# A change to a kernel

A Trainium2 kernel in raw Bass. Each change is traced through the code before it is run; then its result is given, and at the end why.

## The inputs

From the reference program:

~~~python
D_MODEL = 1024
BATCH = 1
SEQ = 256
DEPTH = 1
MEM_LEN = 256
EPS = 1e-6
S5_WIDTH = 512
S5_GROUP = 16
S5_GROUPS = S5_WIDTH // S5_GROUP
S5_STATE = 64
SGU_WIDTH = 1024
SGU_HEADS = 8
SGU_HEAD_DIM = SGU_WIDTH // SGU_HEADS
CHUNK = 128
XATTN_HEADS = 4
XATTN_HEAD_DIM = D_MODEL // XATTN_HEADS
D_FF = ((8 * D_MODEL // 3 + 255) // 256) * 256
OFF_U = S5_WIDTH
OFF_V = OFF_U + SGU_WIDTH
OFF_GA = OFF_V + SGU_WIDTH
OFF_GB = OFF_GA + D_MODEL
IN_COLS = OFF_GB + D_MODEL
DEPTH_2 = 2
HEAD_DIM = 64
NA_HEADS = 8
NA_WIDTH = NA_HEADS * HEAD_DIM
GRID_W = 64
NA_KH_MAX = 8
NA_KW = 16
NA_QCOLS = 16
NA_KCOLS = NA_QCOLS + NA_KW
SW_HEADS = 8
SW_KV_HEADS = 2
SW_GROUP = SW_HEADS // SW_KV_HEADS
SW_WIDTH = SW_HEADS * HEAD_DIM
SW_KV_WIDTH = SW_KV_HEADS * HEAD_DIM
SW_WINDOW = 128
SW_BLOCK = 128
ROT_DIM = HEAD_DIM // 4
ROPE_THETA = 500000.0
OFF_QNA = NA_WIDTH
OFF_KNA = 2 * NA_WIDTH
OFF_VNA = 3 * NA_WIDTH
OFF_QSW = OFF_VNA + SW_WIDTH
OFF_KSW = OFF_QSW + SW_KV_WIDTH
def setup_inputs(seed=0):
    out = dict(first_inputs(seed))
    for name, value in second_inputs(seed + 1).items():
        if name != "x":
            out[name + "_2"] = value
    return out
def setup_inputs(seed=0):
    import zlib
    import numpy as np
    out = dict(_drawn_inputs(seed))
    spreads = {}
    factors = {'mix_norm_g': 4.813,
     's5_lam_re': 64.0,
     's5_lam_im': 25.248,
     's5_log_step': 28.939,
     's5_b_re': 40.496,
     's5_b_im': 40.928,
     's5_c_re': 40.96,
     's5_c_im': 40.208,
     'sgu_ln_g': 8.0,
     'sgu_ln_b': 8.0,
     'sgu_bias': 7.67,
     'xattn_norm_g': 8.0,
     'mem_norm_g': 8.0,
     'ffn_norm_g': 4.039,
     'final_norm_g': 2.759,
     'emb_ln_g_2': 2.87,
     'emb_ln_b_2': 2.811,
     'b_gate_2': 8.0,
     'na_rpb_2': 8.0,
     'sw_sink_2': 8.0,
     'w_branch_na_2': 3.361,
     'w_branch_sw_2': 4.879,
     'w_out_2': 2.759}
    for name, (base, spread) in spreads.items():
        noise = np.random.default_rng([zlib.crc32(name.encode()), seed]).standard_normal(out[name].shape)
        drawn = base * np.exp(spread * noise) if base else spread * noise
        out[name] = __import__('jax').numpy.asarray(drawn.astype(out[name].dtype))
    for name, factor in factors.items():
        out[name] = (out[name] * factor).astype(out[name].dtype)
    return out
~~~

## The kernel

This version passes the check below. Parts that the changes do not touch are left out, as marked.

~~~python
from contextlib import ExitStack
import numpy as np
import concourse.bass as bass
from concourse import mybir
P = 128
TOK = 256
TB = TOK // P
D = 1024
KD = D // P
SLOTS = 7
CHUNK_F = 2048
BANKS = 8
# ... lines 13 to 48 left out
def ffn_chunks(name):
    return [("k2" if part == "down" else "k8", f"{name}_{part}", s) for part, s in FF_ORDER]
def moe_chunks(e):
    out = []
    for part, step in moe_order():
        kind, name = ("k2", "moe_down") if part == "down" else ("k8", "moe_" + part)
        out.append((kind, name, e * MOE_PER + step))
    return out
def moe_order():
    out = []
    for s in range(MOE_PER):
        out += [("gate", s), ("up", s)]
        if s >= 2:
            out.append(("down", s - 2))
    return out + [("down", MOE_PER - 2), ("down", MOE_PER - 1)]
MOE_ORDER = moe_order()
MOE_N = {c: n for n, c in enumerate(MOE_ORDER)}
MOE_FREED = [n + 2 if part == "gate" else n + 1 for n, (part, s) in enumerate(MOE_ORDER)]
LAST = MOE_PER - 1
SCATTER_AT = (3, 6)
PICK_AT = 8
GATHER_AT = LAST - 1
def plan_chunks():
    c = [("k8", "w_in", i) for i in (2, 3, 4, 5, 0, 1) + tuple(range(6, 18))]
    c += [("k8", "w_k", i) for i in range(4)] + [("k8", "w_v", i) for i in range(4)]
    c += [("k8", "w_proj_b", i) for i in range(2)] + [("k4", "s5_w_glu", 0)]
    c += [("k8", "w_proj_b", i) for i in range(2, 4)] + [("k4", "w_proj_a", i) for i in range(2)]
    c += [("k8", w, i) for w in ("w_out", "w_q", "w_xo") for i in range(4)]
    c += ffn_chunks("ffn")
    for layer in range(2):
        c += [("k8", f"w_in_{layer}", i) for i in range(17)]
        c += [("k4", f"w_na_{layer}", i) for i in range(2)] + [("k4", f"w_sw_{layer}", i) for i in range(2)]
        c += [("k8", f"w_out_{layer}", i) for i in range(4)]
        if layer == 0:
            c += ffn_chunks("dense")
    for e in range(MOE_E):
        c += moe_chunks(e)
    return c
def split_plan():
    out = [(("k8", "w_proj_b", i), ("pb", i)) for i in range(2)] + [(("k4", "s5_w_glu", 0), ("glu", 1))]
    out += [(("k8", "w_proj_b", i), ("pb", i)) for i in range(2, 4)]
    out += [(("k4", "w_proj_a", i), ("pa", 2 * i + 1)) for i in range(2)]
    out += [((("k8", "w_" + n, i)), (n, i)) for n in ("out", "q", "xo") for i in range(4)]
    for m in range(2):
        units = [(f"projb{m}", i) for i in range(5)] + [(f"{n}{m}", i) for n in ("qk", "ga") for i in range(4)]
        units += [(f"gb{m}", 2 * i + 1) for i in range(4)]
        out += [(("k8", f"w_in_{m}", i), unit) for i, unit in enumerate(units)]
        out += [(("k8", f"w_out_{m}", i), (f"out{m}", i) if i < 2 else (f"last{m}", TB - 1)) for i in range(4)]
    return out
def bu_block(u):
    return 8 * (u // 4) + u % 4
def plan_units():
    u = []
    def add(name, n):
        u.extend((name, i) for i in range(n))
    add("t_x", 4)
    u += [("zv", 0), ("x_row", 0)] + [("zv", i) for i in range(1, 4)]
    add("t_mem", 4)
    u.append(("xa", 0))
    add("t_b", 8)
    u.append(("xa", 1))
    add("bu", BLK // 2)
    add("kmat", 1)
    add("zu", 4)
    add("ga", 4)
    add("gb", 4)
    add("k", 4)
    u += [("v", 0), ("v", 1)]
    add("sgu", 4)
    u += [("v", 2), ("v", 3)]
    add("y", 4)
    add("pb", 2)
    add("glu", 2)
    u += [("pb", 2), ("pb", 3)]
    add("pa", 4)
    turned_units(u, "out", "t_xattn")
    u += [("q", 0), ("t_xattn", 3)]
    u += [("q", 1), ("q", 2), ("x_s", 0), ("x_s", 1), ("q", 3)]
    u += [("x_t", 0), ("x_s", 2), ("x_t", 1), ("x_s", 3), ("x_o", 0), ("x_o", 1)]
    u += [("x_t", 2), ("x_t", 3), ("x_o", 2), ("x_o", 3)]
# ... lines 129 to 135 stand in the diff
        add(f"t_sw{m}", 3)
        u += [(f"at{m}_s", 0), (f"at{m}_s", 1), (f"ga{m}", 3)]
        pair_units(u, f"at{m}", f"gb{m}", f"bna{m}")
        add(f"bsw{m}", 4)
# ... lines 140 to 146 stand in the diff
        elif m == 1:
            u += [("t_mid1", i) for i in range(2, 4)] + [("idle", 2)]
    u += [("idle", 3), ("pos", 0), ("idle", 4)]
    return u
def turned_units(u, name, turned):
    for i in range(4):
        u.append((name, i))
        if i >= 1:
            u.append((turned, i - 1))
def pair_units(u, name, gate, after):
    for j in range(PAIR_N + 1):
        if j + 1 < PAIR_N:
            u += [(name + "_s", 2 * j + 2), (name + "_s", 2 * j + 3)]
        if j >= 1:
            u += [(name + "_t", 2 * j - 2), (name + "_t", 2 * j - 1)]
        if 0 <= j < PAIR_N:
            u.append((gate, j))
        if j == PAIR_N:
            u += [(after, 0), (after, 1)]
        if j >= 1:
            u.append((name + "_o", j - 1))
    u += [(after, 2), (after, 3)]
CHUNKS = plan_chunks()
CHUNK_AT = {c: n for n, c in enumerate(CHUNKS)}
UNITS = plan_units()
SPLIT = split_plan()
SPLIT_AT = {c: n for n, (c, _) in enumerate(SPLIT)}
BORROWED = {SPLIT_AT[("k8", f"w_in_{m}", 2)]: (m + 1) * FF_STEPS for m in range(2)}
FIRST_OUT = SPLIT_AT[("k8", "w_out", 0)]
LENT = [SPLIT_AT[("k8", f"w_out_{m}", 3)] for m in range(2)]
assert FF_ORDER.index(("up", FF_STEPS - 1)) % SPLITS == 0
WP_EARLY = (FF_ORDER.index(("gate", FF_STEPS - 2)), FF_ORDER.index(("down", FF_STEPS - 3)),
            FF_ORDER.index(("down", FF_STEPS - 2)))
XF_USES = ["out", "t_xattn", "x_o", "t_ffn", "t_in0", "out0", "t_mid0", "t_in1", "out1"]
UNIT_AT = {u: n for n, u in enumerate(UNITS)}
MOE_C0 = CHUNK_AT[("k8", "moe_gate", 0)]
assert len(CHUNKS) % SLOTS == 0 and MOE_C0 % SLOTS == 0 and MOE_CHUNKS % SLOTS == 0
assert len(CHUNK_AT) == len(CHUNKS) and len(UNIT_AT) == len(UNITS)
def build(nc, a, out):
    with ExitStack() as ctx:
        def sb(name, shape, dt=F32):
            return ctx.enter_context(nc.sbuf_tensor(name, shape, dt))
        def sem(name):
            return ctx.enter_context(nc.semaphore(name))
        ring = sb("ring", [P, SLOTS, CHUNK_F])
        h = sb("h", [P, TB, D])
        ident = sb("ident", [P, P])
        gains = sb("gains", [P, 4, KD])
        s5d = sb("s5d", [P, 4])
        bgate = sb("bgate", [P, 2, 16])
        sink = sb("sink", [P, 2, 8])
        st = sb("st", [P, TB, 2, 6])
        mv = sb("mv", [P, TB, 2])
        ve = sb("ve", [P, TB])
        sd = sb("sd", [P, TB])
        rstd = sb("rstd", [P, TB])
        msq = sb("msq", [P, TB])
        warm = sb("warm", [P, 1])
        ysums = sb("ysums", [P, TB, 2])
        ymean = sb("ymean", [P, TB])
        ysq = sb("ysq", [P, TB])
        x_rstd = sb("x_rstd", [P, TB])
        lam_a = sb("lam_a", [P, 2, 2, BLK])
        scan_t = sb("scan_t", [P, 3, 2, BLK])
        kmat = sb("kmat", [P, 2, 4, 32])
        mx = sb("mx", [P, 2, 2 * TB])
        negm = sb("negm", [P, 2, 2 * TB])
        ssum = sb("ssum", [P, 2, 2 * TB])
        rsum = sb("rsum", [P, 2, 2 * TB])
        q_scale = sb("q_scale", [P, 2, TB])
        esink = sb("esink", [P, 2, 2 * TB])
        rt = sb("rt", [P, 12, TB, 8])
        ones = sb("ones", [P, P])
        pass_pos = sb("pass_pos", [P, TB, PASSES])
        pass_w = sb("pass_w", [P, TB, PASSES])
        over = sb("over", [P, 4, PASSES - MOE_E, 8])
        table = sb("table", [P, 8], I32)
        silu = sb("silu", [P, 512])
        psum = ctx.enter_context(nc.psum_tensor("psum", [P, BANKS, BF], F32))
        with ExitStack() as early:
# ... lines 227 to 321 left out
        swmask = big[:, 15360:15872].rearrange("p (b m) -> p b m", b=TB)
        rope = big[:, 15872:15904].rearrange("p (b c f) -> p b c f", b=TB, c=2)
        wr = big[:, 15904:15968].rearrange("p (k e) -> p k e", e=8)
        before = big[:, 15968:16096]
# ... lines 326 to 340 left out
        loads = {n: sem("ld_" + n) for n in (
            "x0", "x1", "mem", "ident", "gains", "prm", "b", "lnv", "sgu", "sbias", "s5d", "cw", "bgate", "sink",
            "nab", "bc0", "ln1", "ln2", "consts")}
# ... lines 344 to 432 left out
        def bank(u):
            return psum[:, UNIT_AT[u] % BANKS, :]
        def open_unit(pe, u):
            n = UNIT_AT[u]
            if n >= BANKS:
                pe.wait_ge(bank_free[n % BANKS], n // BANKS)
        def close_unit(last, u):
            last.then_inc(bank_full[UNIT_AT[u] % BANKS], 1)
# ... lines 441 to 443 left out
        def free_unit(last, u):
            last.then_inc(bank_free[UNIT_AT[u] % BANKS], 1)
# ... lines 446 to 499 left out
        def _(sp):
            for b in range(TB):
                sp.dma_start(h[:, b, :], a["x"][0, b * P:(b + 1) * P, :]).then_inc(loads[f"x{b}"], 16)
            for j in range(SLOTS):
                if j == 1:
                    sp.wait_ge(loads["x1"], 16)
# ... lines 506 to 533 left out
        def _(pool):
# ... lines 535 to 538 left out
            for slot, n in ((0, 0), (2, 1), (3, 2)):
                pool.dma_start(bc[:, slot, :], a["bc"][n:n + 1, :].to_broadcast([P, D])).then_inc(loads["bc0"], 16)
            pool.dma_start(swmask, a["sw_mask"]).then_inc(loads["consts"], 16)
            pool.dma_start(rope, a["rope"]).then_inc(loads["consts"], 16)
            pool.dma_start(wr, a["router"]).then_inc(loads["consts"], 16)
            pool.dma_start(before, a["before"]).then_inc(loads["consts"], 16)
            pool.dma_start(iota, a["iota"]).then_inc(loads["consts"], 16)
            def norm_load(m, which, used):
                pool.wait_ge(xn_ready, used)
                for n in range(2):
                    at = 3 + 4 * m + 2 * which + n
                    pool.dma_start(bc[:, 2 * which + n, :], a["bc"][at:at + 1, :].to_broadcast([P, D])
                                   ).then_inc(loads[("ln1", "ln2")[which]], 16)
            pool.wait_ge(xn_ready, 2)
            pool.dma_start(nabias, a["na_bias"][0]).then_inc(loads["nab"], 16)
# ... lines 554 to 557 left out
            pool.dma_start(nabias, a["na_bias"][1]).then_inc(loads["nab"], 16)
            norm_load(1, 1, 6)
        @block.tensor
        def _(pe):
# ... lines 562 to 569 left out
            def transposes(u0, src, n_units=4):
                for u in range(n_units):
                    open_unit(pe, (u0, u))
                    for j in range(2):
                        for b in range(TB):
                            last = nc.tensor.transpose(
                                bank((u0, u))[:, (2 * j + b) * P:(2 * j + b + 1) * P],
                                src[:, b, (2 * u + j) * P:(2 * u + j + 1) * P], ident[:, :])
                    close_unit(last, (u0, u))
            def block_transposes(u0, src, b):
                for half in range(2):
                    u = (u0, 2 * b + half)
                    open_unit(pe, u)
                    for k in range(4):
                        last = nc.tensor.transpose(bank(u)[:, k * P:(k + 1) * P],
                                                   src[:, b, (4 * half + k) * P:(4 * half + k + 1) * P], ident[:, :])
                    close_unit(last, u)
            def normed_transposes(u0, b, n):
                for half in range(2):
                    pe.wait_ge(xn_ready if half else xn_half, n + 1)
                    u = (u0, 2 * b + half)
                    open_unit(pe, u)
                    for k in range(4):
                        last = nc.tensor.transpose(bank(u)[:, k * P:(k + 1) * P],
                                                   h[:, b, (4 * half + k) * P:(4 * half + k + 1) * P], ident[:, :])
                    close_unit(last, u)
            def form_a(unit, chunk, act_T):
                open_unit(pe, unit)
# ... lines 598 to 604 left out
                close_unit(last, unit)
            def form_a4(name, chunk, act_T, u0):
                w = weights(chunk)
                for u in range(2):
                    open_unit(pe, (name, u0 + u))
# ... lines 610 to 617 left out
                    close_unit(last, (name, u0 + u))
            def form_b(unit, chunk, act_T, turned=None):
                open_unit(pe, unit)
# ... lines 621 to 630 left out
                close_unit(last, unit)
# ... lines 632 to 635 left out
            def split_a(unit, chunk, tiles=(0, 1), x_h=xf_h, x_l=xf_l):
                if 0 in tiles:
                    open_unit(pe, unit)
# ... lines 639 to 646 left out
                if 1 in tiles:
                    close_unit(last, unit)
            def split_a4(name, chunk, x_h, x_l, u0):
                wh, wl = split_chunk(chunk)
                for u in range(2):
                    open_unit(pe, (name, u0 + u))
# ... lines 653 to 660 left out
                    close_unit(last, (name, u0 + u))
            def split_half(unit, chunk, j):
                open_unit(pe, unit)
# ... lines 664 to 670 left out
                close_unit(last, unit)
# ... lines 672 to 687 left out
            def split_b(unit, chunk):
                open_unit(pe, unit)
                for b in range(TB):
                    last = split_b_block(unit, chunk, b, b)
                close_unit(last, unit)
            def turn(unit, added):
                u = unit[1]
                evacuated(pe, (added, u))
                open_unit(pe, unit)
                for j in range(2):
                    for b in range(TB):
                        last = nc.tensor.transpose(bank(unit)[:, (2 * j + b) * P:(2 * j + b + 1) * P],
                                                   h[:, b, (2 * u + j) * P:(2 * u + j + 1) * P], ident[:, :])
                close_unit(last, unit)
            def turned_b(name, turned, x_h, x_l):
                for i in range(1 if name == "out" else 0, 4):
                    open_unit(pe, (name, i))
# ... lines 705 to 709 left out
                    close_unit(last, (name, i))
# ... lines 711 to 726 left out
            def first_b(unit, chunk, split0):
                open_unit(pe, unit)
# ... lines 729 to 740 left out
                close_unit(last, unit)
            def x_scores(i):
                u = ("x_s", i)
                evacuated(pe, ("q", i))
                open_unit(pe, u)
# ... lines 746 to 749 left out
                close_unit(last, u)
            def x_transposes(i):
                u = ("x_t", i)
                pe.wait_ge(prob_ready, head0["x"] + i + 1)
                open_unit(pe, u)
                for m in range(TB):
                    for b in range(TB):
                        last = nc.tensor.transpose(bank(u)[:, (2 * m + b) * P:(2 * m + b + 1) * P],
                                                   prob[:, i % 2, b, m * P:(m + 1) * P], ident[:, :])
                close_unit(last, u)
            def x_values(i):
                u = ("x_o", i)
                evacuated(pe, ("x_t", i))
                open_unit(pe, u)
# ... lines 764 to 768 left out
                close_unit(last, u)
            def pair_attention(name, q_of, k_of, v_of, turned, last_gate, gate_half, early):
                g0 = head0[name]
                for j in range(-1, PAIR_N + 1):
                    if j == 0:
                        last_gate()
                    if j + 1 < PAIR_N:
# ... lines 776 to 778 left out
                        for i in heads:
                            open_unit(pe, (name + "_s", i))
                        for b in range(TB):
                            for i in heads:
# ... lines 783 to 785 left out
                                if b == TB - 1:
                                    close_unit(last, (name + "_s", i))
                    if j >= 1:
                        g = g0 + j - 1
                        pe.wait_ge(prob_ready, g + 1)
                        for hd in range(2):
                            u = (name + "_t", 2 * j - 2 + hd)
                            open_unit(pe, u)
                            for m in range(TB):
                                for b in range(TB):
                                    last = nc.tensor.transpose(
                                        bank(u)[:, (2 * m + b) * P:(2 * m + b + 1) * P],
                                        att[(j - 1) % 2][:, 2 * hd + b, m * P:(m + 1) * P], ident[:, :])
                            close_unit(last, u)
# ... lines 800 to 803 left out
                    if j >= 1:
# ... lines 805 to 807 left out
                        open_unit(pe, u)
# ... lines 809 to 813 left out
                        close_unit(last, u)
# ... lines 815 to 884 left out
            def ffn(name, next_unit, raw=False):
# ... lines 886 to 888 left out
                for n, (part, s) in enumerate(FF_ORDER):
                    if raw and n == 0:
                        first_gate(name)
                        pe.wait_ge(rwide_ready, 1)
                        for b in range(TB):
                            last = nc.tensor.matmul(psum[:, acc_bank(name, 0, 0), b * P:(b + 1) * P], rwide[:, b, :],
                                                    ident[:, :], start=True, stop=True)
# ... lines 896 to 910 left out
            for _ in range(9):
                nc.tensor.matmul(bank(("zv", 0))[:, 0:P], ones[:, :], ones[:, :], start=True, stop=True)
            pe.wait_ge(loads["ident"], 16)
            for b in range(TB):
                pe.wait_ge(loads[f"x{b}"], 16)
                block_transposes("t_x", h, b)
            for _ in range(8):
# ... lines 918 to 920 left out
            open_unit(pe, ("x_row", 0))
            for b in range(TB):
                last = nc.tensor.matmul(bank(("x_row", 0))[:, b * P:(b + 1) * P], x_wide[:, b, :], ident[:, :],
                                        start=True, stop=True)
            close_unit(last, ("x_row", 0))
# ... lines 926 to 932 left out
            for u in range(8):
                open_unit(pe, ("t_b", u))
                for j in range(4):
                    n = 4 * (u % 4) + j
                    last = nc.tensor.transpose(bank(("t_b", u))[:, j * P:(j + 1) * P],
                                               b_wide_f[u // 4][:, n * P:(n + 1) * P], ident[:, :])
                close_unit(last, ("t_b", u))
# ... lines 940 to 942 left out
            for u0 in range(0, BLK // 2, 4):
                group = range(u0, u0 + 4)
                for u in group:
                    open_unit(pe, ("bu", u))
                for j in range(2):
                    for r in range(2):
                        for n in (1, 0):
                            for u in group:
# ... lines 951 to 959 left out
                                if j == r == 1 and n == 0:
                                    close_unit(last, ("bu", u))
            pe.wait_ge(cneg_ready, 1)
            open_unit(pe, ("kmat", 0))
# ... lines 964 to 970 left out
            close_unit(last, ("kmat", 0))
# ... lines 972 to 978 left out
            for i in range(4):
                form_a(("k", i), ("k8", "w_k", i), memT)
            for i in range(2):
                form_b(("v", i), ("k8", "w_v", i), memT)
            pe.wait_ge(zvn_ready, 1)
            pe.wait_ge(loads["sgu"], 16)
            pe.wait_ge(ones_ready, 1)
            for u in range(4):
                open_unit(pe, ("sgu", u))
                for j in range(2):
                    hd = 2 * u + j
                    for b in range(TB):
                        last = nc.tensor.matmul(bank(("sgu", u))[:, j * TOK + b * P:j * TOK + (b + 1) * P],
                                                zv[:, b, hd * P:(hd + 1) * P], sguT[:, hd, :], start=True, stop=True)
                close_unit(last, ("sgu", u))
            for i in range(2, 4):
                form_b(("v", i), ("k8", "w_v", i), memT)
            evacuated(pe, ("kmat", 0))
            for q in range(4):
                open_unit(pe, ("y", q))
                out = [[bank(("y", q))[32 * i:32 * i + 32, odd * SCAN:(odd + 1) * SCAN] for odd in range(2)]
                       for i in range(4)]
                for odd in range(2):
                    for i in range(4):
                        rows = slice(32 * i, 32 * i + 32)
                        nc.tensor.matmul(out[i][odd], kmat[rows, odd, q, :], uT[rows, q, odd::2],
                                         start=(odd == 0), stop=False, skip_group_check=True)
                for r in range(2):
                    if q == 0:
                        pe.wait_ge(first_turned, r + 1)
                    else:
                        pe.wait_ge(states_turned[r], q)
                    for odd in range(2):
                        for i in range(4):
                            fwd, bwd = 4 * q + i, PAIRS + 4 * q + i
                            same, at = (fwd, y_state(q, r, 0, i)) if odd else (bwd, y_state(q, r, 1, i)[:, ::-1])
                            nc.tensor.matmul(out[i][odd], cw[:, r, same, :], at, start=False, stop=False,
                                             skip_group_check=True)
                        for i in range(4):
                            fwd, bwd = 4 * q + i, PAIRS + 4 * q + i
                            if odd:
                                last = nc.tensor.matmul(out[i][1][:, 0:SCAN - 1], cw_lam[:, r, bwd, :],
                                                        y_state(q, r, 1, i)[:, SCAN - 2::-1], start=False,
                                                        stop=(r == 1), skip_group_check=True)
                            else:
                                last = nc.tensor.matmul(out[i][0][:, 1:SCAN], cw_lam[:, r, fwd, :],
                                                        y_state(q, r, 0, i)[:, 0:SCAN - 1], start=False,
                                                        stop=(r == 1), skip_group_check=True)
                close_unit(last, ("y", q))
            pe.wait_ge(zu_split, 1)
            for i in range(2):
                split_a(("pb", i), ("k8", "w_proj_b", i), x_h=zu_h, x_l=zu_l)
            pe.wait_ge(yg_split, 1)
            split_a4("glu", ("k4", "s5_w_glu", 0), yg_h, yg_l, 0)
            for i in range(2, 4):
                split_a(("pb", i), ("k8", "w_proj_b", i), x_h=zu_h, x_l=zu_l)
            pe.wait_ge(ya_split, 2)
            for c in range(2):
                split_a4("pa", ("k4", "w_proj_a", c), ya_h, ya_l, 2 * c)
            first_b(("out", 0), ("k8", "w_out", 0), 0)
            turned_b("out", "t_xattn", xf_h, xf_l)
            evacuated(pe, ("t_xattn", 2))
            open_unit(pe, ("q", 0))
            close_unit(first_a(bank(("q", 0)), split_chunk(("k8", "w_q", 0)), xq_h, xq_l, "t_xattn", "out",
                               lambda last: release(last, ("k8", "w_q", 0))), ("q", 0))
            for i in (1, 2):
                split_a(("q", i), ("k8", "w_q", i), x_h=xq_h, x_l=xq_l)
            x_scores(0)
            x_scores(1)
            split_a(("q", 3), ("k8", "w_q", 3), x_h=xq_h, x_l=xq_l)
            x_transposes(0)
            x_scores(2)
            x_transposes(1)
            x_scores(3)
            x_values(0)
            x_values(1)
            x_transposes(2)
            x_transposes(3)
            x_values(2)
            x_values(3)
# ... lines 1059 to 1070 stand in the diff
                    last = split_b_block((f"projb{m}", i), ("k8", f"w_in_{m}", i), b, b,
                                         turned=f"t_in{m}" if i == 0 else None,
                                         halfway=second_block if (b, i) == (0, 1) else None)
                    if b == TB - 1:
                        close_unit(last, (f"projb{m}", i))
                for i in range(2, 5):
                    split_b((f"projb{m}", i), ("k8", f"w_in_{m}", i))
                for i in range(4):
                    split_a((f"qk{m}", i), ("k8", f"w_in_{m}", 5 + i))
                for i in range(3):
                    split_a((f"ga{m}", i), ("k8", f"w_in_{m}", 9 + i))
                pe.wait_ge(qk_roped, m + 1)
                for u in range(3):
                    open_unit(pe, (f"t_sw{m}", u))
                    for j in range(2 if u < 2 else 1):
                        for b in range(TB):
                            last = nc.tensor.transpose(
                                bank((f"t_sw{m}", u))[:, (2 * j + b) * P:(2 * j + b + 1) * P],
                                qk_t[:, b, (2 * u + j) * P:(2 * u + j + 1) * P], ident[:, :])
                    close_unit(last, (f"t_sw{m}", u))
                def last_gate():
                    split_a((f"ga{m}", 3), ("k8", f"w_in_{m}", 12))
                def half_gate(j):
                    split_half((f"gb{m}", j), ("k8", f"w_in_{m}", 13 + j // 2), j % 2)
                def first_branch():
                    evacuated(pe, (f"at{m}_o", 3))
                    form_a4(f"bna{m}", ("k4", f"w_na_{m}", 0), onT, 0)
                evacuated(pe, (f"qk{m}", 3))
                pair_attention(f"at{m}",
                               lambda i: (qnT if i < 8 else qsT)[64 * (i % 2):64 * (i % 2) + 64, i % 8 // 2, :],
                               lambda i: (knT[64 * (i % 2):64 * (i % 2) + 64, i // 2, :] if i < 8 else
                                          ksT[64 * (i % 2):64 * (i % 2) + 64, :]),
                               lambda i, mb: (v_na[:, mb, i * 64:(i + 1) * 64] if i < 8 else
                                              v_sw[:, mb, (i % 2) * 64:(i % 2) * 64 + 64]),
                               (f"t_sw{m}", 2), last_gate, half_gate, first_branch)
                form_a4(f"bna{m}", ("k4", f"w_na_{m}", 1), onT, 2)
                evacuated(pe, (f"at{m}_o", PAIR_N - 1))
                for c in range(2):
                    form_a4(f"bsw{m}", ("k4", f"w_sw_{m}", c), osT, 2 * c)
                first_b((f"out{m}", 0), ("k8", f"w_out_{m}", 0), 4 * (m + 1))
                split_b((f"out{m}", 1), ("k8", f"w_out_{m}", 1))
                for b in range(TB):
                    open_unit(pe, (f"last{m}", b))
                    for i in range(2):
                        last = split_b_block((f"last{m}", b), ("k8", f"w_out_{m}", 2 + i), b, i)
                    close_unit(last, (f"last{m}", b))
# ... lines 1117 to 1136 stand in the diff
                    if k % 4 == 0:
                        evacuated(pe, ("t_mid1", 2 * b + k // 4))
                    last = nc.tensor.matmul(bank(("router", 0))[:, b * 8:(b + 1) * 8], xT[:, k, b * P:(b + 1) * P],
                                            wr[:, k, :], start=(k == 0), stop=(k == KD - 1))
# ... lines 1141 to 1147 stand in the diff
            both = mask[:, :, :].rearrange("p b e -> p (b e)")
            nc.tensor.matmul(pos[:, 0:16], before_r[:, :], both, start=True, stop=False, skip_group_check=True)
            nc.tensor.matmul(pos[:, 8:16], ones_r[:, :], mask[:, 0, :], start=False, stop=True, skip_group_check=True)
# ... lines 1151 to 1157 stand in the diff
                    if k == 4:
                        pe.wait_ge(h_split, 2)
                    for b in range(TB):
                        for part in (h_h, h_l):
                            last = nc.tensor.matmul(psum[:, 6 + k // 4, (k % 4) * P:(k % 4 + 1) * P],
                                                    part[:, b, k * P:(k + 1) * P], pick[:, b, :],
                                                    start=(b == 0 and part is h_h), stop=(b == 1 and part is h_l))
                            if k == b == 0 and part is h_h:
                                last.then_inc(scattered, 2 * TB)
                    if k == 3:
                        last.then_inc(gathered_half, 1)
                last.then_inc(gathered, 1)
            def pick_rows():
                for b in range(TB):
                    for part in (h_h, h_l):
                        for c in range(2):
                            last = nc.tensor.matmul(psum[:, 6 + c, :], pick[:, b, :], part[:, b, c * 512:(c + 1) * 512],
                                                    start=(b == 0 and part is h_h), stop=(b == 1 and part is h_l),
                                                    skip_group_check=True)
                last.then_inc(rows_picked, 1)
            def turn_rows(n):
                pe.wait_ge(rows_moved, n)
                for k in range(KD):
                    last = nc.tensor.transpose(psum[:, 6 + k // 4, (k % 4) * P:(k % 4 + 1) * P],
                                               picked_rows[:, k * P:(k + 1) * P], ident[:, :])
                last.then_inc(gathered, 1)
            def transpose_pick():
                for b in range(TB):
                    last = nc.tensor.transpose(psum[:, 2 + PICK_AT % 2, b * P:(b + 1) * P], pick[:, b, :].bitcast(F32), ident[:, :])
                last.then_inc(pickT_full, 1)
            def scatter_half(b, c, bank_n):
                nc.tensor.matmul(psum[:, bank_n, :], pickT[:, b, :], o_h[:, c, :], start=True, stop=False)
                nc.tensor.matmul(psum[:, bank_n, :], pickT[:, b, :], o_l[:, c, :],
                                 start=False, stop=True).then_inc(scattered, 1)
            def scatter(p, b, banks):
                for c in range(2):
                    scatter_half(b, c, banks[c])
            f0 = ff0["moe"]
            def split_pair(p, part, s, k):
                n = MOE_N[(part, s)]
                pe.wait_ge(w_split, p * MOE_CHUNKS + (n + 1))
                return [w[:, n % SPLITS, :].rearrange("p (k c) -> p k c", k=k) for w in (w_h, w_l)]
            def half_product(p, half, s, first):
                wh, wl = split_pair(p, ("gate", "up")[half], s, 4)
                out = psum[:, s % 2, :]
                if first and s == 0:
                    pe.wait_ge(xe_high if half else xe_half_high, 1)
                    for i in range(4):
                        k = 4 * half + i
                        last = nc.tensor.matmul(out, xe_h[:, k, :], wh[:, i, :], start=(k == 0), stop=False)
                        if i == 0:
                            last.then_inc(w_used, 1)
                        nc.tensor.matmul(out, xe_h[:, k, :], wl[:, i, :], start=False, stop=False)
                    pe.wait_ge(xe_split if half else xe_half_low, 1)
                    for i in range(4):
                        k = 4 * half + i
                        last = nc.tensor.matmul(out, xe_l[:, k, :], wh[:, i, :], start=False, stop=(k == KD - 1))
                    if half == 1:
                        last.then_inc(u_full, 1)
                    return
                for i in range(4):
                    k = 4 * half + i
                    first = nc.tensor.matmul(out, xe_h[:, k, :], wh[:, i, :], start=(k == 0), stop=False)
                    if i == 0:
                        first.then_inc(w_used, 1)
                    nc.tensor.matmul(out, xe_h[:, k, :], wl[:, i, :], start=False, stop=False)
                    last = nc.tensor.matmul(out, xe_l[:, k, :], wh[:, i, :], start=False, stop=(k == KD - 1))
                if half == 1:
                    last.then_inc(u_full, 1)
            def transpose_h(p, s):
                pe.wait_ge(hT_ready, p * MOE_PER + (f0 + s + 1))
                for k in range(2):
                    last = nc.tensor.transpose(psum[:, 2 + s % 2, k * P:(k + 1) * P],
                                               e_h[:, s % 2, k * P:(k + 1) * P], ident[:, :])
                last.then_inc(hT_full, 1)
            def expert_down(p, s):
                pe.wait_ge(hT_moved, p * MOE_PER + (s + 1))
                wh, wl = split_pair(p, "down", s, 2)
                for k in range(2):
                    for n, (x, w) in enumerate(((eT_h, wh), (eT_h, wl), (eT_l, wh))):
# ... lines 1238 to 1312 left out
        def _(act):
            def load(dst, src, name):
                act.dma_start(dst, src).then_inc(loads[name], 16)
            load(ident[:, :], a["ident"], "ident")
# ... lines 1317 to 1330 left out
            def copy_T_block(u0, dst, b):
                for u in (2 * b, 2 * b + 1):
                    take_unit(act, (u0, u))
                    free_unit(nc.scalar.activation(quarter(dst, u), in_fours(bank((u0, u))), ACT.Copy), (u0, u))
            def copy_T(u0, dst, gain=None):
                for u in range(4):
# ... lines 1337 to 1345 left out
                    free_unit(last, (u0, u))
            def out_of(u, dst, func):
                take_unit(act, u)
                free_unit(nc.scalar.activation(dst, halves(bank(u)), func), u)
# ... lines 1350 to 1361 left out
            def pair_attention(name, dst_of, sink_of, last_gate, gate_half):
                g0 = head0[name]
                for j in range(-1, PAIR_N + 1):
                    if j >= 1:
                        for hd in range(2):
# ... lines 1367 to 1369 left out
                            free_unit(last, u)
# ... lines 1371 to 1387 left out
                    if j >= 1:
                        u = (name + "_o", j - 1)
                        take_unit(act, u)
                        free_unit(nc.scalar.activation(dst_of(j - 1), bank(u)[:, 0:TOK], ACT.Copy, scale=0.5), u)
# ... lines 1392 to 1399 left out
            def high_part(p, n):
# ... lines 1401 to 1404 left out
                src, high, _ = moe_parts(n, w_h, w_l)
# ... lines 1406 to 1465 left out
            act.wait_ge(loads["gains"], 16)
            for b in range(TB):
# ... lines 1468 to 1472 left out
                free_unit(last, u)
# ... lines 1474 to 1479 left out
            def move_zv(i):
# ... lines 1481 to 1485 left out
                free_unit(last, u)
# ... lines 1487 to 1501 left out
            for u in range(8):
# ... lines 1503 to 1506 left out
                free_unit(last, ("t_b", u))
# ... lines 1508 to 1511 left out
            for u in range(0, BLK // 2, 2):
# ... lines 1513 to 1515 left out
                free_unit(last, ("bu", u))
# ... lines 1517 to 1519 left out
            free_unit(last, ("kmat", 0))
            act.dma_start(big[:, 8192:9216], a["sgu_bias"].to_broadcast([P, D])).then_inc(loads["sbias"], 16)
# ... lines 1522 to 1553 left out
            for _ in range(2):
# ... lines 1555 to 1560 left out
            for _ in range(3):
                wp_part()
            for i in range(2):
                take_unit(act, ("glu", i))
                last = nc.scalar.activation(yaT[:, 2 * i:2 * i + 2, :], halves(bank(("glu", i))), ACT.Sigmoid)
                free_unit(last, ("glu", i))
# ... lines 1567 to 1570 left out
            for _ in range(3):
# ... lines 1572 to 1612 left out
            act.wait_ge(loads["bgate"], 16)
            nc.scalar.activation(bgate[:, :, :], bgate[:, :, :], ACT.Copy, scale=0.5).then_inc(bgate_halved, 1)
            act.wait_ge(bgate_halved, 1)
            for m in range(2):
                for b in range(TB):
# ... lines 1618 to 1622 left out
                    copy_xf_block(f"t_in{m}", b)
                for i in range(2):
                    if i == 1:
                        wp_part()
                    out_of((f"projb{m}", i), v_na[:, :, i * 256:(i + 1) * 256], ACT.Copy)
                for i in range(2):
                    wp_part()
                    out_of((f"projb{m}", 2 + i), qk_t[:, :, i * 256:(i + 1) * 256], ACT.Copy)
                u = (f"projb{m}", 4)
# ... lines 1632 to 1635 left out
                free_unit(last, u)
                for i in range(2):
# ... lines 1638 to 1640 left out
                    free_unit(nc.scalar.activation(qnT[:, 2 * i:2 * i + 2, :], halves(bank(u)), ACT.Copy,
# ... lines 1642 to 1645 left out
                def gate(i):
# ... lines 1647 to 1651 left out
                    free_unit(last, (f"ga{m}", i))
# ... lines 1653 to 1655 left out
                for u in range(3):
# ... lines 1657 to 1662 left out
                    free_unit(last, (f"t_sw{m}", u))
# ... lines 1664 to 1666 left out
                def gate_b(j):
                    u = (f"gb{m}", j)
                    take_unit(act, u)
                    free_unit(nc.scalar.activation(gbT[:, j, :], bank(u)[:, 0:TOK], ACT.Tanh,
# ... lines 1671 to 1674 left out
                for _ in range(2):
                    wp_part()
                load_sqrt()
                if m == 0:
                    for n in range(SPLITS - 1):
                        wf_part("dense", n)
                    for b in range(TB):
                        std_block(b)
                        copy_xf_block("t_mid0", b)
# ... lines 1684 to 1766 left out
        def _(dve):
# ... lines 1768 to 1831 left out
            def residual(unit, i, alpha=None):
# ... lines 1833 to 1838 left out
                free_unit(last, unit)
# ... lines 1840 to 1845 left out
            def x_norm(i):
                dve.wait_ge(exp_ready, head0["x"] + i + 1)
                link(V.reciprocal(rsum[:, i % 2, 0:TB], ssum[:, i % 2, 0:TB]))
                for b in range(TB):
                    last = V.tensor_scalar(prob[:, i % 2, b, :], prob[:, i % 2, b, :], rsum[:, i % 2, b:b + 1], None,
                                           ALU.mult)
                    if b == 0:
                        free_unit(last, ("x_s", i))
# ... lines 1854 to 1856 left out
            def pair_attention(name, bias_of, sink_of):
                g0 = head0[name]
                for i in range(PAIR_N):
# ... lines 1860 to 1862 left out
                    for hd in range(2):
# ... lines 1864 to 1872 left out
                        free_unit(last, u)
# ... lines 1874 to 1898 left out
            def xf_rest_of(unit, use, i, x_h, x_l, gain=None):
# ... lines 1900 to 1909 left out
                free_unit(last, unit)
# ... lines 1911 to 1917 left out
            def xf_rest_block(u0, b):
                for u in (2 * b, 2 * b + 1):
                    take_unit(dve, (u0, u))
                    dve.wait_ge(xf_high, 4 * XF_USES.index(u0) + u + 1)
                    free_unit(V.tensor_tensor(quarter(xf_l, u), in_fours(bank((u0, u))),
# ... lines 1923 to 1967 left out
            for b in range(TB):
                dve.wait_ge(loads[f"x{b}"], 16)
                block_stats(h, b, True, EPS)
                u = ("t_x", 2 * b + 1)
                dve.wait_ge(loads["gains"], 16)
                take_unit(dve, u)
                free_unit(V.tensor_tensor(quarter(raw_T, 2 * b + 1), in_fours(bank(u)),
# ... lines 1975 to 1996 left out
            dve.wait_ge(loads["prm"], 16)
# ... lines 1998 to 2014 left out
            free_unit(last, ("x_row", 0))
            V.memset(msq[:, :], 0.0).then_inc(xT_ready, 1)
            dve.wait_ge(b_zeroed, 2)
            dve.wait_ge(loads["mem"], 16)
# ... lines 2019 to 2044 left out
            dve.wait_ge(loads["b"], 16)
# ... lines 2046 to 2063 left out
            dve.wait_ge(loads["cw"], 16)
# ... lines 2065 to 2073 left out
            dve.wait_ge(loads["lnv"], 16)
            layer_norm(zv, ln_v[:, 0, :], ln_v[:, 1, :], EPS).then_inc(zvn_ready, 1)
            for u in range(1, BLK // 2, 2):
# ... lines 2077 to 2079 left out
                free_unit(last, ("bu", u))
# ... lines 2081 to 2107 left out
            dve.wait_ge(loads["sbias"], 16)
            for u in range(4):
# ... lines 2110 to 2115 left out
                free_unit(last, ("sgu", u))
# ... lines 2117 to 2119 left out
            dve.wait_ge(loads["s5d"], 16)
            for q in range(4):
# ... lines 2122 to 2128 left out
                free_unit(last, ("y", q))
            evacuated(dve, ("gb", 3))
            def times_pb(i):
                take_unit(dve, ("pb", i))
                gs = gbT[:, 2 * i:2 * i + 2, :]
                free_unit(V.tensor_tensor(gs, gs, halves(bank(("pb", i))), ALU.mult), ("pb", i))
# ... lines 2135 to 2152 left out
            for i in range(4):
# ... lines 2154 to 2156 left out
                free_unit(last, ("pa", i))
# ... lines 2158 to 2180 left out
            for _ in range(2):
# ... lines 2182 to 2216 left out
            dve.wait_ge(loads["bc0"], 16 * 3)
# ... lines 2218 to 2237 left out
            dve.wait_ge(loads["consts"], 80)
            dve.wait_ge(loads["sink"], 16)
            for m in range(2):
                xf_rest_block(f"t_in{m}", 1)
                for _ in range(6):
                    wp_rest()
                evacuated(dve, (f"projb{m}", 4))
# ... lines 2245 to 2257 left out
                for _ in range(6):
                    wp_rest()
                dve.wait_ge(loads["nab"], 16 * (m + 1))
                pair_attention(f"at{m}", lambda i: nabias[:, i, :, :] if i < 8 else swmask,
# ... lines 2262 to 2267 left out
                for i in range(4):
# ... lines 2269 to 2271 left out
                    free_unit(last, (f"bna{m}", i))
                for i in range(4):
# ... lines 2274 to 2276 left out
                    free_unit(last, (f"bsw{m}", i))
# ... lines 2278 to 2290 left out
                dve.wait_ge(loads["ln1"], 32 * (m + 1))
                for b in range(TB):
# ... lines 2293 to 2295 left out
                    free_unit(V.scalar_tensor_tensor(hs, hs, ALPHA, bank(u), ALU.mult, ALU.add), u)
# ... lines 2297 to 2299 left out
                if m == 0:
                    for b in range(TB):
                        xf_rest_block("t_mid0", b)
# ... lines 2303 to 2305 left out
                    dve.wait_ge(loads["ln2"], 32)
# ... lines 2307 to 2333 left out
            free_unit(last, ("router", 0))
# ... lines 2335 to 2353 left out
            free_unit(V.tensor_copy(m2[:, 0, :], pos[:, 16:24]), ("pos", 0))
# ... lines 2355 to 2470 left out
            dve.wait_ge(loads["ln2"], 64)
# ... lines 2472 to 2524 left out
def layout(i):
# ... lines 2526 to 2558 left out
    return {
        "x": f["x"], "mem": f["mem"], "stream": weight_stream(w),
        "ident": np.eye(P, dtype=np.float32),
# ... lines 2562 to 2592 left out
~~~

## The check

Each version is built for the chip and then run in the instruction-level simulator with its race detector on. The run must end, and the outputs must be finite and agree with the reference within bounds. A version can fail by a data race, a semaphore race, a deadlock, NaN or inf, wrong values, a read of memory that it has not written, or a refusal by the build. The simulator fills memory that was never written with NaN and refuses most reads of bytes that still belong to an earlier tile. The race detector takes semaphore waits and drains, with what follows from them, as order. Queue order serves between TensorE's matmuls and transposes, except in the row-tile case below; on another engine it does not order a compute instruction's write after an earlier compute instruction's read, whatever the distance. It also counts as data races, when nothing orders them, two engines on one PSUM bank and 32-partition quadrant, reads included; two matmuls from different row tiles of one tiling mode into one bank and quadrant; and two Pool instructions in which different Q7 cores both read or both write the same 16 partitions, the cores being counted from each operand's start partition. A wait on an engine's compute instruction covers its earlier compute instructions. Most reads of SBUF or PSUM bytes last written under another tensor's name are refused, padding included.

## Change 1, to the kernel above

~~~diff
--- before.py
+++ after.py
@@ -129,7 +129,7 @@
     turned_units(u, "xo", "t_ffn")
     u.append(("t_ffn", 3))
     for m in range(2):
-        u += [(f"t_in{m}", 0), (f"t_in{m}", 1), (f"projb{m}", 0), (f"projb{m}", 1), (f"t_in{m}", 2), (f"t_in{m}", 3)]
+        u += [(f"t_in{m}", 0), (f"t_in{m}", 1), (f"idle_in{m}", 0), (f"projb{m}", 0), (f"projb{m}", 1), (f"t_in{m}", 2), (f"t_in{m}", 3)]
         u += [(f"projb{m}", i) for i in range(2, 5)]
         add(f"qk{m}", 4)
         add(f"ga{m}", 3)
@@ -140,7 +140,7 @@
         add(f"out{m}", 2)
         add(f"last{m}", TB)
         if m == 0:
-            add("t_mid0", 4)
+            u += [("t_mid0", 0), ("t_mid0", 1), ("idle_mid", 0), ("t_mid0", 2), ("t_mid0", 3)]
     for m in range(5):
         if m == 0:
             u += [("idle", 0)] + [("t_mid1", i) for i in range(2)] + [("idle", 1), ("router", 0)]
@@ -1059,12 +1059,24 @@
             turned_b("xo", "t_ffn", xq_h, xq_l)
             evacuated(pe, ("t_ffn", 2))
             ffn("ffn", UNIT_AT[("t_in0", 0)], True)
+            def keep_busy(u, products, opens=True):
+                if opens:
+                    open_unit(pe, u)
+                for i in range(products):
+                    last = nc.tensor.matmul(bank(u), ident[:, :], swmask.rearrange("p b m -> p (b m)"),
+                                            start=True, stop=True)
+                    if i == 0 and opens and products > 1:
+                        close_unit(last, u)
+                if opens:
+                    free_unit(last, u)
+            pe.wait_ge(loads["consts"], 80)
             for m in range(2):
                 def second_block():
                     pe.wait_ge(acc_free, 2 * m + 2)
                     normed_transposes(f"t_in{m}", 1, 4 * m + 1)
                 pe.wait_ge(acc_free, 2 * m + 1)
                 normed_transposes(f"t_in{m}", 0, 4 * m)
+                keep_busy((f"idle_in{m}", 0), (5, 2)[m])
                 for b, i in ((0, 0), (0, 1), (1, 0), (1, 1)):
                     if b == 0:
                         open_unit(pe, (f"projb{m}", i))
@@ -1117,20 +1129,13 @@
                 if m == 0:
                     for b in range(TB):
                         normed_transposes("t_mid0", b, 2 + b)
+                        keep_busy(("idle_mid", 0), (6, 4)[b], b == 0)
                     evacuated(pe, ("t_mid0", 3))
                     ffn("dense", UNIT_AT[("t_in1", 0)])
-            def keep_busy(n, products):
-                u = ("idle", n)
-                open_unit(pe, u)
-                for _ in range(products):
-                    last = nc.tensor.matmul(bank(u), ident[:, :], swmask.rearrange("p b m -> p (b m)"),
-                                            start=True, stop=True)
-                free_unit(last, u)
-            pe.wait_ge(loads["consts"], 80)
-            keep_busy(0, 2)
+            keep_busy(("idle", 0), 2)
             for b in range(TB):
                 normed_transposes("t_mid1", b, 6 + b)
-                keep_busy(1 + b, 1)
+                keep_busy(("idle", 1 + b), 1)
                 if b == 0:
                     open_unit(pe, ("router", 0))
                 for k in range(KD):
@@ -1141,7 +1146,7 @@
                     if b == k == 0:
                         last.then_inc(chunk_used, 1)
             close_unit(last, ("router", 0))
-            keep_busy(3, 2)
+            keep_busy(("idle", 3), 2)
             pe.wait_ge(mask_ready, 1)
             open_unit(pe, ("pos", 0))
             pos = bank(("pos", 0))
@@ -1151,7 +1156,7 @@
             nc.tensor.matmul(pos[:, 16:24], ones_r[:, :], mask[:, 0, :], start=True, stop=False, skip_group_check=True)
             close_unit(nc.tensor.matmul(pos[:, 16:24], ones_r[:, :], mask[:, 1, :], start=False, stop=True,
                                         skip_group_check=True), ("pos", 0))
-            keep_busy(4, 4)
+            keep_busy(("idle", 4), 4)
             all_banks_free(len(UNITS))
             def first_gather():
                 for k in range(KD):
~~~

### Trace

Step 1. Hunks in order.
- Hunk 1 (UNITS): one unit `("idle_in{m}", 0)` goes between `t_in{m}` 1 and `projb{m}` 0. It moves every later `UNIT_AT` and so every later bank.
- Hunk 2 (UNITS): `("idle_mid", 0)` goes between `t_mid0` 1 and 2.
- Hunk 3 (PE): `keep_busy(u, products, opens)` is now defined before the layer loop. `pe.wait_ge(loads["consts"], 80)` moves with it. A call of 5 or 2 products follows `t_in` block 0.
- Hunk 4 (PE): `idle_mid` is called with 6 products (opens) and then 4 (does not open). The old definition and its wait go. Idle 0, 1 and 2 take the new form.
- Hunks 5 and 6: idle 3 and 4 take the new form.

Step 2. Unit numbers by hand. The list before `t_in0` is 110 units long: 4 t_x, 5 zv/x_row, 4 t_mem, 1, 8 t_b, 1, 16 bu (if `BLK` is 32, as `t_b` with 8 units of 4 blocks shows), 1 kmat, 16 for zu/ga/gb/k, 2, 4, 2, 4 y, 6 for pb and glu with 4 pa, 7, 2, 5, 10, 7, 1. This sum needs a check: through kmat 40, through k 56, v 58, sgu 62, v 64, y 68, pb/glu/pb 74, pa 78, then 85, 87, 92, 102, 109, 110. So `t_in0` 0 stays at 110, bank 6. New banks: `t_in0` 0,1 at 6,7; `idle_in0` 0; `projb0` 0,1 at 1,2; `t_in0` 2,3 at 3,4. A layer was 80 units and is now 81, and `t_mid0` with its idle is 5. So `t_in1` 0 moves from 194 (bank 2) to 196 (bank 4).

Step 3. Does the PE open units in list order? It runs `normed_transposes(f"t_in{m}", 0, ...)`, then `keep_busy((f"idle_in{m}", 0), ...)`, then opens `projb` 0 and 1, with `second_block` halfway through `projb` 1. That is the new list order. `idle_mid` is likewise opened after block 0 of `t_mid0`. No two units eight apart change places.

Step 4. Does an idle unit now break the `bank_full` count? The old idle units never called `close_unit`. That was harmless because the old tail held 11 units and no consumed unit followed an idle on its bank. The new idles stand in mid list, where consumed units do follow. The new code has `if i == 0 and opens and products > 1: close_unit(last, u)`. Trips: `idle_in0` has 5 products, so product 0 increments `bank_full[0]` and product 4 increments `bank_free[0]`. `idle_in1` has 2: product 0 closes, product 1 frees. `idle_mid` has 6: 0 closes, 5 frees. The second `idle_mid` call has `opens` False and increments nothing, so each unit gives one of each.

Step 5. Which idles do not close? Only `idle` 1 and 2, with one product each. The tail in offsets: idle 0 at 0, t_mid1 at 1,2, idle 1 at 3, router 4, t_mid1 at 5,6, idle 2 at 7, idle 3 at 8, pos 9, idle 4 at 10. A consumed unit on idle 1's bank would be offset 11, on idle 2's offset 15; neither exists. pos shares its bank with `t_mid1` 0, which closes. Counts hold to the end.

Step 6. Can a waiter be met by the idle's increment by mistake? `idle_in0` is unit 112: `open_unit` waits `bank_free[0]` >= 14, so unit 104 has been freed by its consumer, which already passed its own wait. The increments on one bank are thereby serial, and unit 120 on bank 0 waits for 15, which the idle's last product supplies. The body of `take_unit` is left out; for these counts it needs one increment per unit.

Step 7. The second `idle_mid` call writes a bank already freed, without opening it. Who could hold the bank? Unit 193 is on bank 1. The next opener of bank 1 is the PE itself at unit 201, and any use by `ffn("dense", ...)` also starts with PE writes. The Trainium skill's PSUM page states that matmuls start and complete in program order, so the idle products land before a later PE write to that bank. A reader of that later write waits on a later PE instruction, which covers the idle products. Unit 185, the previous user, was freed before the first call. Nothing reads the idle result.

Step 8. Operands. `ident[:, :]` is 128 by 128, `swmask` flattened is 15872 - 15360 = 512 floats, which fills one 2 KiB bank and no more. `start=True, stop=True` overwrites. Both operands start at partition 0 over 128 rows, so no second row tile arises. Who writes `swmask` before? Pool's `dma_start(swmask, ...)` increments `consts`; with rope, wr, before and iota that is five times 16 = 80, the value waited for. The later tail calls keep that wait by PE program order, and the router's `wr` reads come after it as well.

Step 9. Can the earlier `consts` wait lock up? Pool issues these five loads straight after `bc0` and ahead of its `xn_ready` waits. DVE already waits `consts` 80 before `xf_rest_block(f"t_in{m}", 1)`, and waits `bc0` before that. Pool's lines 535 to 538 are left out, but bc0 must pass them before the wait on line 2216. Nothing printed makes the loads depend on `t_in0`.

Step 10. Does one unit less of slack deadlock? `projb` 3 is now offset 8 after `t_in` 0, `qk` 0 is offset 10 after the idle. `t_in` block 0 is freed by ACT/DVE work that does not need `projb` 3. At `t_mid0` the idle waits on `bsw0` 2, which DVE frees before the norm that lets `t_mid0` begin. Each wait is on earlier work.

Step 11. Do the FFN accumulators meet the shifted banks? Before `second_block` waits `acc_free` 2m+2, the PE formerly opened offsets 0 to 3 and now opens 0 to 4. If `acc_bank(name, 1, c)` were at offset 4, `projb` 1 would write a bank that DVE still reads. `acc_bank` is left out. Its `name` argument and `ffn`'s `UNIT_AT[("t_in0", 0)]` argument suggest banks counted from the unit list, but no printed line shows it. If block 0's accumulators come first, offset 4 is covered by `acc_free` 2m+1. This remains open without a printed conflict.

Step 12. Tail into the MoE banks. New tail: idle 0 bank 5, t_mid1 6,7, idle 1 at 0, router 1, t_mid1 2,3, idle 2 at 4, idle 3 at 5, pos 6, idle 4 at 7. `first_gather` writes banks 6 and 7. pos is freed by the DVE copy of `pos[:, 16:24]`, and `all_banks_free(len(UNITS))` stands ahead of the gather; idle 4 is a PE write in queue order.

Step 13. Weighing. No printed line leads to a failure. The riskiest new access is the ten `idle_mid` products, four of them after the free, closed by `open_unit(pe, u)` for the first six and by TensorE order for the rest. The shifted `projb` 1 bank against the unseen `acc_bank` is the remaining doubt, and would show as a PSUM race. The forecast is a pass.

Verdict before the run: it passes the check (chance of passing: 77 in 100).

### Result

The version passed the check.

## Why change 1 passed

A near version deadlocked:

~~~text
DeadlockException: Deadlock detected!
simulate(): machine quiescent with 54 timeline(s) still parked — deadlock:
  core 0 I-1066: parked on SemWait { wait: SyncWait { sync_type: semaphore, id: 156, ant_name: Some("xn_ready"), wait_mode: sem_ge_imm, wait_value: Some(4), wait_reg: None }, receive_overhead_ns: 8 }
  core 0 I-11048: parked on SemWait { wait: SyncWait { sync_type: semaphore, id: 108, ant_name: Some("bank_full0"), wait_mode: sem_ge_imm, wait_value: Some(16), wait_reg: None }, receive_overhead_ns: 8 }
[cut]
~~~

From that version to this one:

~~~diff
--- before.py
+++ after.py
@@ -1063,7 +1063,9 @@
                 if opens:
                     open_unit(pe, u)
-                for _ in range(products):
+                for i in range(products):
                     last = nc.tensor.matmul(bank(u), ident[:, :], swmask.rearrange("p b m -> p (b m)"),
                                             start=True, stop=True)
+                    if i == 0 and opens and products > 1:
+                        close_unit(last, u)
                 if opens:
                     free_unit(last, u)
~~~

The place most likely to break is the `bank_full` count. The rule is in the code: `close_unit` adds one to `bank_full[UNIT_AT[u] % BANKS]`, and consumers wait for a count by unit number, so every unit ahead of a consumed one on its bank must add one. The body of `take_unit` is left out, but the message shows the count.

`("idle_in0", 0)` is unit 112, bank 0. The next on that bank is unit 120, `("qk0", 0)`. Units 0, 8, ..., 120 are sixteen, so the wait is for 16. Without a close from unit 112 the bank can reach only 15.

The near version lacks `if i == 0 and opens and products > 1:` with its `close_unit(last, u)`, and I-11048 parks on `bank_full0` at 16. Its engine is not named; likely it is the consumer of `("qk0", 0)`. I-1066, waiting for `xn_ready` 4, is likely `norm_load` on Pool, downstream of the stall.

Here products of 5, 2 and 6 close on the first and free on the last. The second `idle_mid` call has `opens` False and adds nothing; its writes to the freed bank stay ahead of later PE writes, since the PSUM page has matmuls complete in program order. The tail idles of one product need no close: no consumed unit follows them on their banks.

On a chip. No chip run of this version is shown, and a pass in the simulator leaves that open.

The trace in hindsight. Steps 4 to 6 decided it: one close and one free for each inserted unit, with unit 120 the next on bank 0. The near version's wait for 16 confirms the 112 of step 2.

Two details are false. Step 10 has "`qk` 0 is offset 10 after the idle"; it is offset 10 after `t_in` 0 and 8 after the idle (120 - 112), which is why the two share bank 0. Step 9 has "the wait on line 2216"; 2216 ends a left-out stretch, and `dve.wait_ge(loads["bc0"], 16 * 3)` stands just after it. Neither changes the conclusion of its step.

Step 2 inferred `BLK`, and its 80 units a layer rest on an unprinted `PAIR_N`. Step 6 rested on the unseen `take_unit`, step 9 on unseen Pool lines, step 11 on the unseen `acc_bank`. The pass settles step 11's doubt about the bank of `projb` 1, and that the `consts` wait does not lock up, in the simulator only.

To carry over. When a filler unit is inserted into a list whose positions set banks and semaphore counts, check that it makes both the full and the free increment whenever a consumed unit later falls on its bank.
